# RWKV stage: the key-norm chain moved into the LoRA loop, the two norm rows given separate homes, and per-pair key normalisation spread around the first pair's vector steps

A Trainium2 kernel in raw Bass, reviewed for correctness before it was run.

## The reference

~~~python
import jax
import jax.numpy as jnp
from jax import lax
import numpy as np
D_MODEL = 1024
BATCH = 1
SEQ = 512
DEPTH = 1
HEAD_DIM = 64
N_ATT_HEADS = 8
N_RWKV_HEADS = 8
D_ATT = N_ATT_HEADS * HEAD_DIM
D_RWKV = N_RWKV_HEADS * HEAD_DIM
D_MIX = D_ATT + D_RWKV
ROPE_THETA = 500000.0
N_IDX_HEADS = 8
IDX_DIM = 32
TOPK_MAX = 256
Q_BLOCK = 128
D_DECAY_LORA = 32
D_AAA_LORA = 32
D_GATE_LORA = 64
RWKV_GN_EPS = 64e-5
N_EXPERTS = 32
TOP_K_EXPERTS = 4
D_FF_EXPERT = 1024
SWIGLU_LIMIT = 7.0
SWIGLU_ALPHA = 1.702
MOE_BLOCK = 128
RMS_EPS = 1e-6
ATT_COL_SIZES = (D_ATT, D_ATT, D_ATT, N_IDX_HEADS * IDX_DIM, IDX_DIM, N_IDX_HEADS)
RWKV_COL_SIZES = (D_RWKV, D_RWKV, D_RWKV, D_DECAY_LORA, D_AAA_LORA, D_GATE_LORA)
D_ATT_COLS = 3 * D_ATT + N_IDX_HEADS * IDX_DIM + IDX_DIM + N_IDX_HEADS
D_RWKV_COLS = 3 * D_RWKV + D_DECAY_LORA + D_AAA_LORA + D_GATE_LORA
D_IN = D_ATT_COLS + D_RWKV_COLS
kernel_name = "hybrid_dsa_rwkv7_moe_layer"
def _split_cols(z, sizes):
    return jnp.split(z, np.cumsum(sizes)[:-1].tolist(), axis=-1)
def rms_norm(x, w):
    xf = x.astype(jnp.float32)
    y = xf * lax.rsqrt(jnp.mean(xf * xf, axis=-1, keepdims=True) + RMS_EPS)
    return (y * w.astype(jnp.float32)).astype(x.dtype)
def partial_rotary(x, positions):
    d = x.shape[-1]
    rot = d // 4
    half = rot // 2
    inv_freq = ROPE_THETA ** (-jnp.arange(half, dtype=jnp.float32) / half)
    ang = positions.astype(jnp.float32)[..., None] * inv_freq
    ang = ang.reshape(ang.shape[:2] + (1,) * (x.ndim - 3) + (half,))
    cos, sin = jnp.cos(ang), jnp.sin(ang)
    xf = x.astype(jnp.float32)
    x1, x2, rest = xf[..., :half], xf[..., half:rot], xf[..., rot:]
    out = jnp.concatenate([x1 * cos - x2 * sin, x2 * cos + x1 * sin, rest], axis=-1)
    return out.astype(x.dtype)
def dsa_sparse_attention(q, k, v, iq, ik, iw):
    B, T, H, dh = q.shape
    n_sel = min(TOPK_MAX, T // 4)
    nb = T // Q_BLOCK
    idx_scale = (IDX_DIM * N_IDX_HEADS) ** -0.5
    att_scale = HEAD_DIM ** -0.5
    batch_ix = jnp.arange(B)[:, None, None]
    s_pos = jnp.arange(T)
    def to_blocks(a):
        return a.reshape((B, nb, Q_BLOCK) + a.shape[2:]).swapaxes(0, 1)
    def one_block(args):
        qb, iqb, iwb, start = args
        t_pos = start + jnp.arange(Q_BLOCK)
        dots = jnp.einsum("bqhd,bsd->bqhs", iqb, ik, preferred_element_type=jnp.float32)
        score = jnp.einsum("bqh,bqhs->bqs", iwb.astype(jnp.float32), jax.nn.relu(dots)) * idx_scale
        causal = s_pos[None, :] <= t_pos[:, None]
        score = jnp.where(causal[None], score, -jnp.inf)
        _, sel = lax.top_k(score, n_sel)
        valid = sel <= t_pos[None, :, None]
        k_sel = k[batch_ix, sel]
        v_sel = v[batch_ix, sel]
        logits = jnp.einsum("bqhd,bqkhd->bhqk", qb, k_sel, preferred_element_type=jnp.float32) * att_scale
        logits = jnp.where(valid[:, None], logits, -jnp.inf)
        p = jax.nn.softmax(logits, axis=-1)
        return jnp.einsum("bhqk,bqkhd->bqhd", p.astype(v.dtype), v_sel)
    starts = jnp.arange(nb) * Q_BLOCK
    out = lax.map(one_block, (to_blocks(q), to_blocks(iq), to_blocks(iw), starts))
    return out.swapaxes(0, 1).reshape(B, T, H, dh)
def token_shift(z, mu):
    prev = jnp.pad(z, ((0, 0), (1, 0), (0, 0)))[:, :-1]
    return z + (prev - z) * mu
def rwkv7_time_mix(r, k, v, wd, ad, gd, w0, w2, a0, a2, g2, k_k, k_a, r_k, ln_w, ln_b):
    B, T, _ = r.shape
    H, N = N_RWKV_HEADS, HEAD_DIM
    f32 = jnp.float32
    r, k, v, wd, ad, gd = (z.astype(f32) for z in (r, k, v, wd, ad, gd))
    log_w = -jax.nn.softplus(-(w0 + jnp.tanh(wd) @ w2)) - 0.5
    decay = jnp.exp(-jnp.exp(log_w))
    a = jax.nn.sigmoid(a0 + ad @ a2)
    g = jax.nn.sigmoid(gd) @ g2
    kk = (k * k_k).reshape(B, T, H, N)
    kk = kk * lax.rsqrt(jnp.maximum(jnp.sum(kk * kk, axis=-1, keepdims=True), 1e-24))
    k = k * (1.0 + (a - 1.0) * k_a)
    heads = lambda z: z.reshape(B, T, H, N)
    r, decay, k, v, a = heads(r), heads(decay), heads(k), heads(v), heads(a)
    def step(S, inp):
        r_t, w_t, k_t, v_t, kk_t, a_t = inp
        sa = jnp.einsum("bhij,bhj->bhi", S, kk_t)
        S = (S * w_t[:, :, None, :]
             - sa[..., None] * (kk_t * a_t)[:, :, None, :]
             + v_t[..., None] * k_t[:, :, None, :])
        return S, jnp.einsum("bhij,bhj->bhi", S, r_t)
    xs = tuple(z.swapaxes(0, 1) for z in (r, decay, k, v, kk, a))
    _, y = lax.scan(step, jnp.zeros((B, H, N, N), f32), xs)
    y = y.swapaxes(0, 1)
    mean = jnp.mean(y, axis=-1, keepdims=True)
    var = jnp.mean(jnp.square(y - mean), axis=-1, keepdims=True)
    y = ((y - mean) * lax.rsqrt(var + RWKV_GN_EPS)).reshape(B, T, H * N) * ln_w + ln_b
    bonus = jnp.sum(r * k * r_k, axis=-1, keepdims=True) * v
    return (y + bonus.reshape(B, T, H * N)) * g
def moe_ffn(xn, router_w, router_b, w_gu, b_gu, w_dn, b_dn):
    B, T, D = xn.shape
    n_tok = B * T
    xt = xn.reshape(n_tok, D)
    logits = (xt @ router_w + router_b).astype(jnp.float32)
    top_val, top_e = lax.top_k(logits, TOP_K_EXPERTS)
    gates = jax.nn.softmax(top_val, axis=-1)
    n_asg = n_tok * TOP_K_EXPERTS
    flat_e = top_e.reshape(n_asg)
    flat_tok = jnp.arange(n_asg, dtype=jnp.int32) // TOP_K_EXPERTS
    order = jnp.argsort(flat_e)
    se, stok, sg = flat_e[order], flat_tok[order], gates.reshape(n_asg)[order]
    counts = jnp.zeros((N_EXPERTS,), jnp.int32).at[flat_e].add(1)
    padded = (counts + MOE_BLOCK - 1) // MOE_BLOCK * MOE_BLOCK
    start = jnp.cumsum(counts) - counts
    pend = jnp.cumsum(padded)
    pstart = pend - padded
    dest = pstart[se] + (jnp.arange(n_asg, dtype=jnp.int32) - start[se])
    n_rows = (-(-n_asg // MOE_BLOCK) + N_EXPERTS) * MOE_BLOCK
    n_blk = n_rows // MOE_BLOCK
    row_tok = jnp.full((n_rows,), n_tok, jnp.int32).at[dest].set(stok)
    row_g = jnp.zeros((n_rows,), jnp.float32).at[dest].set(sg)
    blk_e = jnp.clip(jnp.searchsorted(pend, jnp.arange(n_blk) * MOE_BLOCK, side="right"), 0, N_EXPERTS - 1)
    x_pad = jnp.concatenate([xt, jnp.zeros((1, D), xt.dtype)], axis=0)
    xb = x_pad[row_tok].reshape(n_blk, MOE_BLOCK, D)
    def expert_block(args):
        xblk, e = args
        hgu = xblk @ w_gu[e] + b_gu[e]
        glu = jnp.minimum(hgu[:, :D_FF_EXPERT], SWIGLU_LIMIT)
        lin = jnp.clip(hgu[:, D_FF_EXPERT:], -SWIGLU_LIMIT, SWIGLU_LIMIT)
        act = (lin + 1.0) * glu * jax.nn.sigmoid(SWIGLU_ALPHA * glu)
        return act @ w_dn[e] + b_dn[e]
    yb = lax.map(expert_block, (xb, blk_e)).reshape(n_rows, D)
    y = jax.ops.segment_sum(yb * row_g[:, None].astype(yb.dtype), row_tok, num_segments=n_tok + 1)[:n_tok]
    return y.reshape(B, T, D)
def setup_inputs(seed: int = 0) -> dict:
    key = jax.random.key(seed)
    ks = jax.random.split(key, 24)
    f32 = jnp.float32
    L = DEPTH
    def nrm(kk, shape, scale):
        return jax.random.normal(kk, shape, f32) * scale
    return {
        "x": nrm(ks[0], (BATCH, SEQ, D_MODEL), 1.0),
        "positions": jnp.tile(jnp.arange(SEQ, dtype=jnp.int32)[None], (BATCH, 1)),
        "norm1_w": 1.0 + nrm(ks[1], (L, D_MODEL), 0.02),
        "w_in": nrm(ks[2], (L, D_MODEL, D_IN), D_MODEL ** -0.5),
        "q_norm_w": 1.0 + nrm(ks[3], (L, HEAD_DIM), 0.02),
        "k_norm_w": 1.0 + nrm(ks[4], (L, HEAD_DIM), 0.02),
        "rwkv_mu": jax.random.uniform(ks[5], (L, D_RWKV_COLS), f32),
        "rwkv_w0": jax.random.uniform(ks[6], (L, D_RWKV), f32, -5.0, 1.0),
        "rwkv_w2": nrm(ks[7], (L, D_DECAY_LORA, D_RWKV), 0.1),
        "rwkv_a0": nrm(ks[8], (L, D_RWKV), 0.1),
        "rwkv_a2": nrm(ks[9], (L, D_AAA_LORA, D_RWKV), D_AAA_LORA ** -0.5),
        "rwkv_g2": nrm(ks[10], (L, D_GATE_LORA, D_RWKV), D_GATE_LORA ** -0.5),
        "rwkv_k_k": 0.85 + nrm(ks[11], (L, D_RWKV), 0.05),
        "rwkv_k_a": 1.0 + nrm(ks[12], (L, D_RWKV), 0.05),
        "rwkv_r_k": nrm(ks[13], (L, N_RWKV_HEADS, HEAD_DIM), 0.1),
        "rwkv_ln_w": 1.0 + nrm(ks[14], (L, D_RWKV), 0.02),
        "rwkv_ln_b": nrm(ks[15], (L, D_RWKV), 0.01),
        "w_out": nrm(ks[16], (L, D_MIX, D_MODEL), D_MIX ** -0.5),
        "norm2_w": 1.0 + nrm(ks[17], (L, D_MODEL), 0.02),
        "router_w": nrm(ks[18], (L, D_MODEL, N_EXPERTS), D_MODEL ** -0.5),
        "router_b": nrm(ks[19], (L, N_EXPERTS), 0.01),
        "exp_w_gu": nrm(ks[20], (L, N_EXPERTS, D_MODEL, 2 * D_FF_EXPERT), D_MODEL ** -0.5),
        "exp_b_gu": nrm(ks[21], (L, N_EXPERTS, 2 * D_FF_EXPERT), 0.01),
        "exp_w_down": nrm(ks[22], (L, N_EXPERTS, D_FF_EXPERT, D_MODEL), D_FF_EXPERT ** -0.5),
        "exp_b_down": nrm(ks[23], (L, N_EXPERTS, D_MODEL), 0.01),
    }
def reference(x, positions, norm1_w, w_in, q_norm_w, k_norm_w, rwkv_mu, rwkv_w0, rwkv_w2,
              rwkv_a0, rwkv_a2, rwkv_g2, rwkv_k_k, rwkv_k_a, rwkv_r_k, rwkv_ln_w, rwkv_ln_b,
              w_out, norm2_w, router_w, router_b, exp_w_gu, exp_b_gu, exp_w_down, exp_b_down):
    B, T, _ = x.shape
    h = x
    for l in range(DEPTH):
        xn = rms_norm(h, norm1_w[l])
        z = xn @ w_in[l]
        att_cols, rw_cols = z[..., :D_ATT_COLS], z[..., D_ATT_COLS:]
        q, k, v, iq, ik, iw = _split_cols(att_cols, ATT_COL_SIZES)
        q = partial_rotary(rms_norm(q.reshape(B, T, N_ATT_HEADS, HEAD_DIM), q_norm_w[l]), positions)
        k = partial_rotary(rms_norm(k.reshape(B, T, N_ATT_HEADS, HEAD_DIM), k_norm_w[l]), positions)
        v = v.reshape(B, T, N_ATT_HEADS, HEAD_DIM)
        iq = partial_rotary(iq.reshape(B, T, N_IDX_HEADS, IDX_DIM), positions)
        ik = partial_rotary(ik, positions)
        att = dsa_sparse_attention(q, k, v, iq, ik, iw).reshape(B, T, D_ATT)
        rw_cols = token_shift(rw_cols, rwkv_mu[l])
        r, kr, vr, wd, ad, gd = _split_cols(rw_cols, RWKV_COL_SIZES)
        rw = rwkv7_time_mix(r, kr, vr, wd, ad, gd, rwkv_w0[l], rwkv_w2[l], rwkv_a0[l], rwkv_a2[l],
                            rwkv_g2[l], rwkv_k_k[l], rwkv_k_a[l], rwkv_r_k[l], rwkv_ln_w[l], rwkv_ln_b[l])
        h = h + jnp.concatenate([att, rw.astype(h.dtype)], axis=-1) @ w_out[l]
        h = h + moe_ffn(rms_norm(h, norm2_w[l]), router_w[l], router_b[l], exp_w_gu[l], exp_b_gu[l],
                        exp_w_down[l], exp_b_down[l]).astype(h.dtype)
    return h
_drawn_inputs = setup_inputs
def setup_inputs(seed=0):
    import zlib
    import numpy as np
    out = dict(_drawn_inputs(seed))
    spreads = {}
    factors = {'q_norm_w': 3.945,
     'k_norm_w': 3.22,
     'rwkv_ln_b': 3.236,
     'exp_b_gu': 8.0,
     'exp_b_down': 8.0}
    for name, (base, spread) in spreads.items():
        noise = np.random.default_rng([zlib.crc32(name.encode()), seed]).standard_normal(out[name].shape)
        drawn = base * np.exp(spread * noise) if base else spread * noise
        out[name] = jnp.asarray(drawn.astype(out[name].dtype))
    for name, factor in factors.items():
        out[name] = (out[name] * factor).astype(out[name].dtype)
    return out
~~~

## The kernel before

This version passed the check below.

Parts that the change does not touch are left out, as marked.

~~~python
from contextlib import ExitStack
import numpy as np
import concourse.bass as bass
from concourse import mybir
F32 = mybir.dt.float32
F32R = mybir.dt.float32r
BF16 = mybir.dt.bfloat16
I32 = mybir.dt.int32
U32 = mybir.dt.uint32
ALU = mybir.AluOpType
ACT = mybir.ActivationFunctionType
AX = mybir.AxisListType
P = 128
T, D = 512, 1024
NT, KD = T // P, D // P
HD, NH = 64, 8
DH = NH * HD
NP = DH // P
NI, DI = 8, 32
ATT_COLS = 3 * DH + NI * DI + DI + NI
LORA = 128
RW_COLS = 3 * DH + LORA
RW_TILES = RW_COLS // P
N_SEL = min(256, T // 4)
NEG = -3.0e38
OFF = -1.0e30
CH = 64
NC = T // CH
LEVELS = [1, 2, 4, 8, 16, 32]
HALF = P // 2
DECAY = float(np.exp(np.float64(-0.5)))
RMS_EPS, GN_EPS = 1e-6, 64e-5
NE, TOPE, FF = 32, 4, 1024
LIMIT, ALPHA = 7.0, 1.702
MAXB = NE + (T * TOPE) // P
NBT = MAXB + 2
WQ, WK, WV, WI = 0, DH, 2 * DH, 3 * DH
PAR_ROWS = [("norm1_w", KD), ("norm2_w", KD), ("rwkv_mu", RW_TILES), ("rwkv_w0", NP), ("rwkv_a0", NP),
# ... lines 39 to 43 left out
N_PAR = _n
# ... lines 45 to 55 left out
def memory(nc, ctx):
    m = Places()
    K = 1024
# ... lines 59 to 62 left out
    def sem(name):
        return ctx.enter_context(nc.semaphore(name))
# ... lines 65 to 83 left out
    m.bank = [ctx.enter_context(nc.psum_tensor(f"bank{i}", [P, 512], F32)) for i in range(8)]
# ... lines 85 to 115 left out
def constants(nc, m, A):
# ... lines 117 to 122 left out
    with nc.Block() as block:
# ... lines 124 to 128 left out
        def _(act):
# ... lines 130 to 134 left out
            act.dma_start(m.pos.bitcast(I32), A["positions"][0].rearrange("(t p) -> p t", p=P),
                          allow_slow_non_contiguous=True).then_inc(m.pos_loaded, 16)
            act.dma_start(m.qkw[:, 0, :], A["q_norm_w"][0].partition_broadcast(P)).then_inc(m.qkw_loaded, 16)
            act.dma_start(m.qkw[:, 1, :], A["k_norm_w"][0].partition_broadcast(P)).then_inc(m.qkw_loaded, 16)
# ... lines 139 to 142 left out
            act.wait_ge(rms_var, 1)
            nc.scalar.activation(m.rstd, m.ss, ACT.Sqrt).then_inc(rms_root, 1)
        @block.vector
        def _(dve):
            V = nc.vector
            dve.wait_ge(ss_ready, NT)
            V.tensor_scalar(m.ss, m.ss, 1.0 / D, RMS_EPS, ALU.mult, ALU.add).then_inc(rms_var, 1)
            dve.wait_ge(rms_root, 1)
            V.reciprocal(m.rstd, m.rstd).then_inc(rms_ok, 1)
            dve.wait_ge(rms_ok, 1)
            for t in range(NT):
                V.tensor_scalar(m.xh3[:, t, :], m.h3[:, t, :], m.rstd[:, t:t + 1], None, ALU.mult).then_inc(xhat_ready, 1)
        @block.gpsimd
        def _(pool):
# ... lines 157 to 189 left out
def project(nc, m, A):
    ident, bank = m.ident, m.bank
    CI = NI * DI + DI + NI
    SW = 256
# ... lines 194 to 196 left out
    TOKEN_MAJOR = 8
# ... lines 198 to 223 left out
    xhat_ready, x_up = m.xhat_ready, m_sem("x_transposed")
    xhi_ok, xlo_ok = m_sem("x_hi_ready"), m_sem("x_lo_ready")
    proj_up, proj_kept = m_sem("projection_up"), m_sem("projection_kept")
    idx_rot, idxT_up, idxT_kept = m_sem("index_rotated"), m_sem("index_transposed"), m_sem("indexT_kept")
    dot_up, relu_kept, relu_used = m_sem("dots_up"), m_sem("relu_kept"), m_sem("relu_used")
    scored, causal, taken, mask_ok = m_sem("scored"), m_sem("causal"), m_sem("keys_taken"), m_sem("mask_ready")
    ang_ready, trig_ready = m_sem("angles_ready"), m_sem("trig_ready")
    shifted = m_sem("tokens_shifted")
    qk_ss, qk_root, qk_ready, qk_up = m_sem("qk_squares"), m_sem("qk_root"), m_sem("qk_ready"), m_sem("qk_up")
    qkT_act, qkT_dve = m_sem("qkT_by_act"), m_sem("qkT_by_dve")
    dch, ach, pch = m_sem("dve_step"), m_sem("act_step"), m_sem("pool_step")
    TAIL = 1
    groups = [(n, t) for n in range(TOKEN_MAJOR) for t in range(NT if n != TAIL else 1)]
    groups += [(TOKEN_MAJOR + j // 2, j) for j in range(RW_TILES)]
    upto = [sum(1 for g in groups if g[0] <= n) for n in range(len(slices))]
    LOW_AT = {(3, 6): 9, (2, 5): 11, (2, 13): 12, (1, 4): 13, (1, 12): 14}
    DOT_TILES = [3, 2, 1]
    tailT = m.misc[0:CI - SW, 4128:4640]
    tail_up, tail_kept = m_sem("index_tail_up"), m_sem("index_tail_kept")
    half_ssq = lambda a: m.ssq[:, a * NT * NH:(a + 1) * NT * NH]
    w_dram = A["w_in"][0].rearrange("(k p) n -> p k n", p=P)
    with nc.Block() as block:
        @block.sync
        def _(sp):
            for n, (at, w) in enumerate(slices):
                if n >= 2:
                    sp.wait_ge(hi_ok, n - 1)
                    sp.wait_ge(lo_ok, n - 1)
                sp.dma_start(view(m.ring, n), w_dram[:, :, at:at + w]).then_inc(w_loaded[n % 2], 16)
        @block.gpsimd
        def _(pool):
# ... lines 255 to 264 left out
            def causal_mask(n):
                t = DOT_TILES[n]
                pool.wait_ge(taken, n + 1)
                d = m.maskb[t][:, t * P:(t + 1) * P]
                nc.gpsimd.affine_select(out=d, in_=d, compare_op=ALU.is_ge, fill=OFF, base=0,
# ... lines 270 to 287 left out
        def _(pe):
# ... lines 289 to 320 left out
            def dots(n):
                t = DOT_TILES[n]
                for h in range(NI):
# ... lines 324 to 327 left out
                    nc.tensor.matmul(bank[5 + i % 2][:, 0:(t + 1) * P], idxT[o:o + 32, h // 4, t * P:(t + 1) * P],
                                     idxT[o:o + 32, 2, 0:(t + 1) * P], start=True, stop=True).then_inc(dot_up, 1)
            for g in range(0, upto[1] + 1):
                group(g)
# ... lines 332 to 359 left out
                if i == 0:
                    pe.wait_ge(proj_kept, len(groups))
                src = (qz, kz)[i // NP]
                for t in range(NT):
                    mm = nc.tensor.transpose(bank[i][:, t * P:(t + 1) * P],
                                             src[:, t, (i % NP) * P:(i % NP + 1) * P], ident)
                mm.then_inc(qk_up, 1)
        @block.scalar
        def _(act):
            link = Chain(act, ach)
            act.wait_ge(ang_ready, 1)
            nc.scalar.activation(m.sin, m.ang, ACT.Sin)
            nc.scalar.activation(m.cos, m.ang2, ACT.Sin).then_inc(trig_ready, 1)
            def high_part(n):
                act.wait_ge(w_loaded[n % 2], 16 * (n // 2 + 1))
                if n >= 2:
                    act.wait_ge(proj_up, upto[n - 2])
                nc.scalar.activation(view(m.win_hi, n), view(m.ring, n), ACT.Copy).then_inc(hi_ok, 1)
            high_part(0)
            high_part(1)
            act.wait_ge(x_up, 1)
            for k in range(KD):
                nc.scalar.activation(x_hi[:, k, :], bank[k][:, :], ACT.Copy, scale=m.par[:, k:k + 1]).then_inc(xhi_ok, 1)
            def keep(g):
                n, j = groups[g]
# ... lines 385 to 391 left out
                else:
# ... lines 393 to 396 left out
                    nc.scalar.activation(prev[:, j % 2, :], bank[g % 4][:, :], ACT.Copy,
                                         scale=m.par[:, mu:mu + 1]).then_inc(proj_kept, 1)
            def keep_relu(n):
                t = DOT_TILES[n]
# ... lines 401 to 412 left out
            for n in range(len(slices)):
# ... lines 414 to 426 left out
                if n in (4, 6):
                    a = (n - 4) // 2
                    act.wait_ge(qk_ss, a + 1)
                    nc.scalar.activation(half_ssq(a), half_ssq(a), ACT.Sqrt).then_inc(qk_root, 1)
            for i in range(2 * NP):
                act.wait_ge(qk_up, i + 1)
# ... lines 433 to 437 left out
        def _(dve):
            V = nc.vector
# ... lines 440 to 462 left out
            V.tensor_scalar(m.ang2, m.ang2, pi_in, -pi_in, ALU.min, ALU.max)
            V.tensor_scalar(m.ang, m.ang, pi_in, -pi_in, ALU.min, ALU.max).then_inc(ang_ready, 1)
            def low_part(n):
                dve.wait_ge(hi_ok, n + 1)
# ... lines 467 to 476 left out
            sin = m.sin.rearrange("p (t f) -> p t f", t=NT)
            def rotate(z, heads, half, step, r):
                shape = [P, NT, heads, half]
                c = cos[:, :, 0:8:step].unsqueeze(2).to_broadcast(shape)
# ... lines 481 to 532 left out
            for n, t in enumerate(DOT_TILES):
# ... lines 534 to 547 left out
                for step in range(N_SEL // 8):
# ... lines 549 to 551 left out
                    link(V.match_replace(out=score[t], in_to_replace=m.m8, in_values=score[t], imm_value=NEG))
                V.tensor_scalar(m.maskb[t], score[t], NEG, OFF, ALU.is_gt, ALU.mult).then_inc(taken, 1)
                if n == 0:
                    low_part(10)
# ... lines 556 to 561 left out
def attention(nc, m, A):
# ... lines 563 to 565 left out
    NU = len(units)
# ... lines 567 to 569 left out
    SB, TB, OB = bank[0:3], bank[3:5], bank[5:7]
# ... lines 571 to 574 left out
    with nc.Block() as block:
        @block.tensor
        def _(pe):
            def scores(u):
# ... lines 579 to 582 left out
                nc.tensor.matmul(SB[u % 3][:, 0:(t + 1) * P], qT[o:o + HD, h // 2, t * P:(t + 1) * P],
                                 kT[o:o + HD, h // 2, 0:(t + 1) * P], start=True, stop=True).then_inc(logits_up, 1)
            def transposes(u):
                t, h = units[u]
# ... lines 587 to 611 left out
        def _(dve):
            V = nc.vector
            link = Chain(dve, dch)
            def scale(u):
                t, h = units[u]
                dve.wait_ge(exp_done, u + 1)
                V.reciprocal(m.rsum[:, u:u + 1], m.rsum[:, u:u + 1]).then_inc(rec, 1)
                dve.wait_ge(rec, u + 1)
                p = prob[:, u % 3, 0:(t + 1) * P]
                V.tensor_scalar(p, p, m.rsum[:, u:u + 1], None, ALU.mult).then_inc(scaled, 1)
            for u in range(NU + 1):
                if u < NU:
# ... lines 624 to 629 left out
                    dve.wait_ge(masked, u + 1)
                    V.tensor_reduce(m.nmx[:, u:u + 1], lg, AX.X, ALU.max, negate=True).then_inc(maxed, 1)
                if u >= 1:
                    scale(u - 1)
        @block.scalar
        def _(act):
# ... lines 636 to 642 left out
            def keep_out(t):
                act.wait_ge(pv_done, NH * (t + 1))
                nc.scalar.activation(m.xT[:, 0:NP, t * P:(t + 1) * P],
                                     OB[t % 2][:, :].rearrange("p (c t) -> p c t", c=NP),
                                     ACT.Copy).then_inc(att_kept, 1)
            for u in range(NU + 4):
                if u < NU:
# ... lines 650 to 653 left out
                    nc.scalar.activation(prob[:, u % 3, 0:(t + 1) * P], logit[:, u % 3, 0:(t + 1) * P], ACT.Exp,
                                         bias=m.nmx[:, u:u + 1], accum_out=m.rsum[:, u:u + 1]).then_inc(exp_done, 1)
                if 2 <= u < NU + 2:
                    keep_probT(u - 2)
# ... lines 658 to 667 left out
def rwkv(nc, m, A):
# ... lines 669 to 674 left out
    KV = area(m.w, 4096, 2048, "p (c j n) -> p c j n", c=NC, j=NP)
    betaE_tok = area(m.w, 6144, 2048, "p (t n) -> p t n", t=NT)
    RB = area(m.w, 8192, 4096, "p (h t) -> p h t", h=NH)
    S = area(m.w, 12288, (NC + 1) * NP * HD, "p (c j n) -> p c j n", c=NC + 1, j=NP)
    nSA = area(m.w, 14592, 2048, "p (t n) -> p t n", t=NT)
    lora_w = m.w[:, 16640:17152]
    L = area(m.xh, 0, 2048, "p (j t) -> p j t", j=NP)
    a = area(m.xh, 2048, 2048, "p (j t) -> p j t", j=NP)
    kk = area(m.ring, 0, 2048, "p (j t) -> p j t", j=NP)
    sq = area(m.ring, 2048, 2048, "p (j t) -> p j t", j=NP)
    norm = m.w[0:NH, 16640:17152]
    keepmask = m.ring[:, 6144:6656]
    LT, AK, Tm, TT, RK = (area(m.ring, 2048 + 1024 * i, 1024, "p (h t) -> p h t", h=2) for i in (0, 1, 2, 3, 5))
    Pm = area(m.ring, 6144, 512, "p (h t) -> p h t", h=2)
    W1 = area(m.ring, 6656, 512, "p (h t n) -> p h t n", h=2, t=NT)
    g = area(m.misc, 0, 2048, "p (j t) -> p j t", j=NP)
    Dd, kapE, betaE, tmp = m.misc[:, 2048:2560], m.misc[:, 2560:3072], m.misc[:, 3072:3584], m.misc[:, 5120:5632]
    al_tok, kapE_tok, v_tok = (area(m.misc, 3584 + 512 * i, 512, "p (t n) -> p t n", t=NT) for i in range(3))
    LTm = [Dd, tmp]
    omka = m.nmx[:, 0:NP]
    ysq = area(m.xh, 0, 2048, "p (j t) -> p j t", j=NP)
    m.wo = m.ring[:, :].rearrange("p (k n) -> p k n", k=KD)
    sem = m.sem
    lora_loaded, lora_act = sem("lora_w_loaded"), sem("lora_inputs_ready")
    up = sem("rwkv_product_up")
    by_act, by_dve = sem("rwkv_taken_by_act"), sem("rwkv_taken_by_dve")
    rate_ok, sq_ok, n2_max, n2_root, inverted = (sem(n) for n in (
        "rates_summed", "kk_squared", "kk_norm_floored", "kk_norm_root", "norms_inverted"))
    decay_ok, inv_ok, rk_ok, vec_ok = sem("decay_ready"), sem("inverse_decay_ready"), sem("rk_ready"), sem("pair_vectors_ready")
    lvl_ok, tt_ok = sem("level_masked"), sem("first_inverse_ready")
    dch, pch, ach = sem("rwkv_dve_step"), sem("rwkv_pool_step"), sem("rwkv_act_step")
    sa_up, sa_ok, ds_up, base_ok, s_ok = (sem(n) for n in (
        "removed_up", "removed_ready", "state_change_up", "state_base_ready", "state_ready"))
    y_up, y_ok, gn_up, gn_ctr, gn_sq, gn_root, scaled = (sem(n) for n in (
        "y_up", "y_ready", "gn_product_up", "gn_centred", "gn_squared", "gn_root", "mix_scaled"))
    m.wo_loaded = sem("w_out_loaded")
    made = [(("lora", p, x), "act") for p in range(NP) for x in "wag"] + [(("n2",), "dve")]
    made += [(("inv", p), "dve") for p in range(NP)]
    for p in range(NP):
        made += [((n, p), "act") for n in ("vT", "alT", "kapT", "betT")] + [(("bonus", p), "dve")]
        made += [((n, p, hh), "dve") for n in ("LT", "AK", "RK", "RB") for hh in range(2)]
        made += [(("T", p, 1, hh), "dve") for hh in range(2)]
        for b in LEVELS[1:]:
            for hh in range(2):
                made += [(("TT", p, b // 2, hh), "act")] * (b > 2) + [(("P", p, b, hh), "dve")]
            made += [(("T", p, b, hh), "dve") for hh in range(2)]
        made += [(("TT", p, LEVELS[-1], hh), "act") for hh in range(2)]
        made += [(("W1", p), "act"), (("nA", p), "act"), (("U", p), "act"), (("Yv", p), "act")]
# ... lines 723 to 726 left out
    taken_sem = {"act": by_act, "dve": by_dve}
    def bk(key):
        return bank[(n_up[key] - 1) % 8]
    def wait_taken(engine, key):
        engine.wait_ge(taken_sem[taker[key]], taken[taker[key]][key])
    def firsts(x, b):
        return x.rearrange("p (t n x c) -> p t n x c", t=NT, x=2, c=b)[:, :, :, 0, :]
    with nc.Block() as block:
        @block.sync
        def _(sp):
            sp.dma_start(lora_w[0:32, :], A["rwkv_w2"][0]).then_inc(lora_loaded, 16)
            sp.dma_start(lora_w[32:64, :], A["rwkv_a2"][0]).then_inc(lora_loaded, 16)
            sp.dma_start(lora_w[64:128, :], A["rwkv_g2"][0]).then_inc(lora_loaded, 16)
            sp.wait_ge(up, n_up[("KV", NP - 1, 1)])
            sp.wait_ge(by_act, taken["act"][("Yv", NP - 1)])
            sp.dma_start(m.wo, A["w_out"][0].rearrange("(k p) n -> p k n", p=P)).then_inc(m.wo_loaded, 16)
        @block.tensor
        def _(pe):
            def begin(key):
                n = n_up[key]
                if n > 8:
                    wait_taken(pe, made[n - 9][0])
                return bk(key)
            def end(mm):
                mm.then_inc(up, 1)
            MM = nc.tensor.matmul
            pe.wait_ge(lora_loaded, 48)
            pe.wait_ge(lora_act, 1)
            for p in range(NP):
                for x, lo, hi in (("w", 0, 32), ("a", 32, 64), ("g", 64, 128)):
                    o = begin(("lora", p, x))
                    end(MM(o[:, :], lora_w[lo:hi, p * P:(p + 1) * P], zr[lo:hi, 12, :], start=True, stop=True))
            o = begin(("n2",))
            for p in range(NP):
                pe.wait_ge(sq_ok, p + 1)
                mm = MM(o[0:NH, :], m.heads[:, p, :], sq[:, p, :], start=(p == 0), stop=(p == NP - 1))
            end(mm)
            pe.wait_ge(inverted, 1)
            for p in range(NP):
                o = begin(("inv", p))
                end(MM(o[:, :], m.spread[0:NH, p * P:(p + 1) * P], norm, start=True, stop=True))
            for p in range(NP):
                pe.wait_ge(vec_ok, p + 1)
                for n, src in (("vT", zr[:, 8 + p, :]), ("alT", kk[:, p, :]), ("kapT", kapE), ("betT", betaE)):
                    o = begin((n, p))
                    for t in range(NT):
                        mm = nc.tensor.transpose(o[:, t * P:(t + 1) * P], src[:, t * P:(t + 1) * P], ident)
                    end(mm)
                o = begin(("bonus", p))
                end(MM(o[:, :], m.headsum, tmp, start=True, stop=True))
                beta, alpha, kappa, rho = a[:, p, :], kk[:, p, :], zr[:, 4 + p, :], zr[:, p, :]
# ... lines 778 to 848 left out
                for i in range(2):
# ... lines 850 to 854 left out
                    end(mm)
            pe.wait_ge(by_act, len(taken["act"]))
            pe.wait_ge(by_dve, len(taken["dve"]))
            for c in range(NC):
                r, t = slice(CH * (c % 2), CH * (c % 2 + 1)), c // 2
# ... lines 860 to 884 left out
            pe.wait_ge(y_ok, NT)
            pe.wait_ge(m.wo_loaded, 16)
            def head_sum(p):
                if p >= 2:
                    pe.wait_ge(gn_ctr, p - 1)
                MM(bank[p % 2][:, :], m.headsum, xT[:, NP + p, :], start=True, stop=True).then_inc(gn_up, 1)
            def spread_root(p):
                if p >= 2:
                    pe.wait_ge(scaled, p - 1)
                MM(bank[p % 2][:, :], m.spread[0:NH, p * P:(p + 1) * P], norm, start=True, stop=True).then_inc(gn_up, 1)
            head_sum(0)
            head_sum(1)
            out_group(nc, m, 0, range(NP))
            head_sum(2)
            head_sum(3)
            out_group(nc, m, 1, range(NP))
            pe.wait_ge(gn_ctr, NP)
            for p in range(NP):
                pe.wait_ge(gn_sq, p + 1)
                mm = MM(bank[0][0:NH, :], m.heads[:, p, :], ysq[:, p, :], start=(p == 0), stop=(p == NP - 1))
            mm.then_inc(gn_up, 1)
            out_group(nc, m, 2, range(NP))
            out_group(nc, m, 3, range(NP))
            pe.wait_ge(inverted, 2)
            spread_root(0)
            spread_root(1)
# ... lines 911 to 915 left out
        def _(pool):
            G = nc.gpsimd
            link = Chain(pool, pch)
            for p in range(NP):
                link(G.tensor_scalar(kk[:, p, :], zr[:, 4 + p, :], par("rwkv_k_k", p), None, ALU.mult))
                G.tensor_tensor(sq[:, p, :], kk[:, p, :], kk[:, p, :], ALU.mult).then_inc(sq_ok, 1)
            G.memset(S[:, 0, :, :], 0.0).then_inc(s_ok, 1)
            for p in range(NP):
                for hh in range(2):
                    wait_taken(pool, ("LT", p, hh))
                    if hh == 1:
                        pool.wait_ge(up, n_up[("bonus", p)])
                    G.tensor_tensor(LTm[hh].rearrange("p (t n) -> p t n", t=NT),
                                    LT[:, hh, :].rearrange("p (t n) -> p t n", t=NT),
                                    m.pairs.unsqueeze(1).to_broadcast([P, NT, P]), ALU.mult).then_inc(lvl_ok, 1)
                    pool.wait_ge(lvl_ok, 2 * p + hh + 1)
                    if p >= 1 and hh == 0:
                        pool.wait_ge(up, n_up[("U", p - 1)])
                    G.tensor_tensor(TT[:, hh, :].rearrange("p (t n) -> p t n", t=NT),
                                    ident.unsqueeze(1).to_broadcast([P, NT, P]),
                                    LTm[hh].rearrange("p (t n) -> p t n", t=NT), ALU.subtract).then_inc(tt_ok, 1)
            for c in range(NC - 1):
                pool.wait_ge(s_ok, c + 1)
                if c == 0:
                    pool.wait_ge(by_dve, len(taken["dve"]))
                de = m.dend.rearrange("p (j c) -> p j c", j=NP)[:, :, c:c + 1].to_broadcast([P, NP, HD])
                link(G.tensor_tensor(S[:, c + 1, :, :], S[:, c, :, :], de, ALU.mult))
                G.tensor_tensor(S[:, c + 1, :, :], S[:, c + 1, :, :], KV[:, c, :, :], ALU.add).then_inc(base_ok, 1)
        @block.scalar
        def _(act):
            C = nc.scalar.activation
            def take(key, *args, **kw):
                act.wait_ge(up, n_up[key])
                C(*args, **kw).then_inc(by_act, 1)
            C(zr[0:32, 12, :], zr[0:32, 12, :], ACT.Tanh)
            C(zr[64:128, 12, :], zr[64:128, 12, :], ACT.Sigmoid).then_inc(lora_act, 1)
            for p in range(NP):
                take(("lora", p, "w"), L[:, p, :], bk(("lora", p, "w"))[:, :], ACT.Sigmoid, bias=par("rwkv_w0", p))
                take(("lora", p, "a"), a[:, p, :], bk(("lora", p, "a"))[:, :], ACT.Sigmoid, bias=par("rwkv_a0", p))
                take(("lora", p, "g"), g[:, p, :], bk(("lora", p, "g"))[:, :], ACT.Copy)
            def decays(p):
                C(Dd, L[:, p, :], ACT.Exp, scale=-DECAY).then_inc(decay_ok, 1)
                C(L[:, p, :], L[:, p, :], ACT.Exp, scale=DECAY).then_inc(inv_ok, 1)
            act.wait_ge(n2_max, 1)
            C(norm, norm, ACT.Sqrt).then_inc(n2_root, 1)
            act.wait_ge(rate_ok, NP)
            decays(0)
            for p in range(NP):
                if p >= 1:
                    act.wait_ge(up, n_up[("KV", p - 1, 1)])
                for n, dst in (("vT", v_tok[:, :, :]), ("alT", al_tok[:, :, :]), ("kapT", kapE_tok[:, :, :]),
                               ("betT", betaE_tok[:, :, p * P:(p + 1) * P])):
                    take((n, p), dst, bk((n, p))[:, :].rearrange("p (t n) -> p t n", t=NT), ACT.Copy)
                if p < NP - 1:
                    act.wait_ge(up, n_up[("T", p, 1, 1)])
                    act.wait_ge(tt_ok, 2 * p + 2)
                    decays(p + 1)
# ... lines 973 to 975 left out
                take(("W1", p), W1, bk(("W1", p))[:, :].rearrange("p (h t n) -> p h t n", h=2, t=NT), ACT.Copy)
                take(("nA", p), nA[:, p, :], bk(("nA", p))[:, :], ACT.Copy, scale=-1.0)
                take(("U", p), nU[:, :, p * P:(p + 1) * P], bk(("U", p))[:, :].rearrange("p (t n) -> p t n", t=NT),
                     ACT.Copy, scale=-1.0)
                take(("Yv", p), xT[:, NP + p, :], bk(("Yv", p))[:, :], ACT.Copy)
            for p in range(NP):
                act.wait_ge(gn_ctr, p + 1)
                C(ysq[:, p, :], xT[:, NP + p, :], ACT.Square).then_inc(gn_sq, 1)
            act.wait_ge(gn_up, NP + 1)
            C(norm, bank[0][0:NH, :], ACT.Sqrt, scale=1.0 / HD, bias=m.eps[0:NH, 1:2]).then_inc(gn_root, 1)
        @block.vector
        def _(dve):
            V = nc.vector
            link = Chain(dve, dch)
            def take(key, ins):
                ins.then_inc(by_dve, 1)
            ka = PAR_AT["rwkv_k_a"]
            link(V.tensor_scalar(omka, m.par[:, ka:ka + NP], -1.0, 1.0, ALU.mult, ALU.add))
            link(V.memset(keepmask, 1.0))
            link(V.memset(keepmask.rearrange("p (c t) -> p c t", c=NC)[:, :, 0:1], 0.0))
            for p in range(NP):
                wait_taken(dve, ("lora", p, "a"))
                V.tensor_tensor_scan(out=L[:, p, :], data0=keepmask, data1=L[:, p, :], initial=0.0, op0=ALU.mult,
                                     op1=ALU.add).then_inc(rate_ok, 1)
                dve.wait_ge(sq_ok, p + 1)
                link(V.tensor_scalar(tmp, a[:, p, :], par("rwkv_k_a", p), omka[:, p:p + 1], ALU.mult, ALU.add))
                link(V.tensor_tensor(zr[:, 4 + p, :], zr[:, 4 + p, :], tmp, ALU.mult))
            dve.wait_ge(up, n_up[("n2",)])
            V.tensor_scalar(norm, bk(("n2",))[0:NH, :], 1e-24, None, ALU.max).then_inc(n2_max, 1)
            dve.sem_inc(by_dve, 1)
            dve.wait_ge(n2_root, 1)
            V.reciprocal(norm, norm).then_inc(inverted, 1)
            for p in range(NP):
                dve.wait_ge(up, n_up[("inv", p)])
                take(("inv", p), V.tensor_tensor(kk[:, p, :], kk[:, p, :], bk(("inv", p))[:, :], ALU.mult))
            dve.wait_ge(by_dve, taken["dve"][("inv", NP - 1)])
            c3 = lambda x: x.rearrange("p (c t) -> p c t", c=NC)
            t3 = lambda x: x.rearrange("p (t n) -> p t n", t=NT)
            def vector_step(p, i):
                r, k = zr[:, p, :], zr[:, 4 + p, :]
                de = c3(Dd)[:, :, CH - 1:CH].to_broadcast([P, NC, CH])
                if i == 0:
                    link(V.tensor_tensor(a[:, p, :], a[:, p, :], kk[:, p, :], ALU.mult))
                elif i == 1:
                    dve.wait_ge(decay_ok, p + 1)
                    link(V.scalar_tensor_tensor(out=tmp, in0=k, scalar=par("rwkv_r_k", p), in1=r, op0=ALU.mult,
                                                op1=ALU.mult))
# ... lines 1023 to 1027 left out
                elif i == 4:
                    dve.wait_ge(inv_ok, p + 1)
                    link(V.tensor_tensor(k, k, L[:, p, :], ALU.mult))
                elif i == 5:
                    link(V.tensor_tensor(a[:, p, :], a[:, p, :], L[:, p, :], ALU.mult))
                elif i == 6:
                    V.tensor_tensor(c3(kapE), c3(k), de, ALU.mult)
                elif i == 7:
                    V.tensor_copy(m.dend.rearrange("p (j c) -> p j c", j=NP)[:, p, :].unsqueeze(2), c3(Dd)[:, :, CH - 1:CH])
                    V.tensor_tensor(c3(betaE), c3(a[:, p, :]), de, ALU.mult).then_inc(vec_ok, 1)
            for i in range(8):
                vector_step(0, i)
            for p in range(NP):
                v = zr[:, 8 + p, :]
                dve.wait_ge(up, n_up[("bonus", p)])
                take(("bonus", p), V.tensor_tensor(v, bk(("bonus", p))[:, :], v, ALU.mult))
                for n, dst, mask in (("LT", LT, m.strict), ("AK", AK, m.strict), ("RK", RK, m.incl), ("RB", None, m.incl)):
                    for hh in range(2):
                        dve.wait_ge(up, n_up[(n, p, hh)])
                        o = RB[:, 2 * p + hh, :] if dst is None else dst[:, hh, :]
                        take((n, p, hh), V.tensor_tensor(t3(o), t3(bk((n, p, hh))[:, :]),
                                                         mask.unsqueeze(1).to_broadcast([P, NT, P]), ALU.mult))
                for hh in range(2):
                    key = ("T", p, 1, hh)
                    dve.wait_ge(up, n_up[key])
                    take(key, V.tensor_tensor(t3(Tm[:, hh, :]), ident.unsqueeze(1).to_broadcast([P, NT, P]),
                                              t3(bk(key)[:, :]), ALU.subtract))
                for b in LEVELS[1:]:
                    first = 4 * LEVELS.index(b) - 8
                    for hh in range(2):
                        key = ("P", p, b, hh)
                        dve.wait_ge(up, n_up[key])
                        take(key, V.tensor_tensor(t3(Pm[:, hh, 0:NT * HALF]), t3(bk(key)[:, 0:NT * HALF]),
                                                  m.level[b].unsqueeze(1).to_broadcast([P, NT, HALF]), ALU.mult))
                        if p < NP - 1 and 0 <= first + hh < 8:
                            vector_step(p + 1, first + hh)
                    for hh in range(2):
                        key = ("T", p, b, hh)
                        dve.wait_ge(up, n_up[key])
                        x = firsts(Tm[:, hh, :], b)
                        take(key, V.tensor_tensor(x, x, bk(key)[:, 0:NT * HALF].rearrange(
# ... lines 1069 to 1071 left out
                for i in range(2):
                    key = ("KV", p, i)
                    dve.wait_ge(up, n_up[key])
                    take(key, V.tensor_copy(KV[:, i:NC:2, p, :],
                                            bk(key)[:, 0:NT * HD].rearrange("p (c n) -> p c n", c=NT)))
            dve.wait_ge(by_act, len(taken["act"]))
            for c in range(NC):
                r, t = slice(CH * (c % 2), CH * (c % 2 + 1)), c // 2
# ... lines 1080 to 1095 left out
            for p in range(NP):
                y = xT[:, NP + p, :]
                dve.wait_ge(gn_up, p + 1)
                V.scalar_tensor_tensor(out=y, in0=bank[p % 2][:, :], scalar=-1.0 / HD, in1=y, op0=ALU.mult,
                                       op1=ALU.add).then_inc(gn_ctr, 1)
            for p in range(NP):
                y, v = xT[:, NP + p, :], zr[:, 8 + p, :]
                dve.wait_ge(gn_sq, p + 1)
                V.scalar_tensor_tensor(out=y, in0=y, scalar=par("rwkv_ln_w", p), in1=g[:, p, :], op0=ALU.mult, op1=ALU.mult)
                link(V.scalar_tensor_tensor(out=v, in0=v, scalar=par("rwkv_ln_b", p), in1=g[:, p, :], op0=ALU.add,
                                            op1=ALU.mult))
            dve.wait_ge(gn_root, 1)
            V.reciprocal(norm, norm).then_inc(inverted, 1)
            for p in range(NP):
                y = xT[:, NP + p, :]
                dve.wait_ge(gn_up, NP + 2 + p)
                V.tensor_tensor(y, y, bank[p % 2][:, :], ALU.mult).then_inc(scaled, 1)
                dve.wait_ge(scaled, p + 1)
                link(V.tensor_tensor(y, y, zr[:, 8 + p, :], ALU.add))
def route(nc, m, A):
    bank, ident, xT, h3, xh3 = m.bank, m.ident, m.xT, m.h3, m.xh3
    m.bias = m.misc[:, 3072:4608].bitcast(BF16)
# ... lines 1118 to 1135 left out
    OH = w[:, 1024:1536].rearrange("p (t k e) -> p t k e", t=NT, k=TOPE)
    prod = w[:, 1536:2048].rearrange("p (t k e) -> p t k e", t=NT, k=TOPE)
    M = w[:, 2048:2176].rearrange("p (t e) -> p t e", t=NT)
# ... lines 1139 to 1163 left out
    with nc.Block() as block:
# ... lines 1165 to 1175 left out
        def _(pool):
            G = nc.gpsimd
# ... lines 1178 to 1196 left out
        def _(pe):
            MM = nc.tensor.matmul
# ... lines 1199 to 1225 left out
        def _(act):
# ... lines 1227 to 1229 left out
            act.wait_ge(var_ok, 1)
            nc.scalar.activation(m.rstd, m.ss, ACT.Sqrt).then_inc(root_ok, 1)
            act.wait_ge(x_up, 1)
            n2 = PAR_AT["norm2_w"]
            for k in range(0, KD, 2):
                nc.scalar.activation(xT[:, k, :], bank[k][:, :], ACT.Copy, scale=m.par[:, n2 + k:n2 + k + 1]).then_inc(xa, 1)
            for t in range(NT):
                act.wait_ge(xn_ok, t + 1)
# ... lines 1238 to 1246 left out
        def _(dve):
            V = nc.vector
# ... lines 1249 to 1258 left out
            for t in range(NT):
                V.tensor_scalar(xh3[:, t, :], h3[:, t, :], m.rstd[:, t:t + 1], None, ALU.mult).then_inc(xh_ok, 1)
            dve.wait_ge(x_up, 1)
            n2 = PAR_AT["norm2_w"]
            for k in range(1, KD, 2):
                V.tensor_scalar(xT[:, k, :], bank[k][:, :], m.par[:, n2 + k:n2 + k + 1], None, ALU.mult).then_inc(xv, 1)
            dve.wait_ge(n2_in, 16)
            for t in range(NT):
# ... lines 1267 to 1274 left out
            for t in range(NT):
                link(V.max(out=top[:, t, :], in_=lg[:, t, :]))
                link(V.max_index(out=topi[:, t, :], in_max=top[:, t, :], in_values=lg[:, t, :]))
            V.tensor_scalar(nv0, top[:, :, 0], -1.0, None, ALU.mult).then_inc(v0_ok, 1)
            link(V.tensor_copy(topf, topi))
            dve.wait_ge(iota_ok, 1)
# ... lines 1281 to 1320 left out
def experts(nc, m, A, out):
    bank, ident, h3, raw4 = m.bank, m.ident, m.h3, m.raw4
    NS = 12
# ... lines 1324 to 1357 left out
    with nc.Block() as block:
# ... lines 1359 to 1380 left out
        def _(pe):
            MM = nc.tensor.matmul
# ... lines 1383 to 1403 left out
            def scatter(i, before):
# ... lines 1405 to 1407 left out
                MM(bank[6 + i % 2][:, :], place[:, i // 2, :], yb[0][:, c], start=True, stop=False)
                MM(bank[6 + i % 2][:, :], place[:, i // 2, :], yb[1][:, c], start=False, stop=True).then_inc(add_up, 1)
            def passes(outs, stationary, w, c0, q, first=False):
                for j, o in enumerate(outs):
# ... lines 1412 to 1475 left out
        def _(act):
            C = nc.scalar.activation
# ... lines 1478 to 1494 left out
            def sigmoid(i, before):
                act.wait_ge(glu_ok, before + (i + 1))
                c = slice(i * 512, (i + 1) * 512)
                C(sig[:, c], glu[:, c], ACT.Sigmoid, scale=ALPHA).then_inc(sig_ok, 1)
            high_part(0, 0)
            high_part(1, 0)
# ... lines 1501 to 1528 left out
        def _(dve):
            V = nc.vector
# ... lines 1531 to 1560 left out
            with dve.Fori(0, n) as b:
# ... lines 1562 to 1577 left out
                def clip_glu(i):
                    dve.wait_ge(h_up, b * 4 + (2 * i + 1))
                    V.tensor_scalar(glu[:, half[i]], bank[i][:, :], LIMIT, None, ALU.min).then_inc(glu_ok, 1)
                def clip_linear(i):
                    dve.wait_ge(h_up, b * 4 + (2 * i + 2))
                    V.tensor_scalar(lin[:, half[i]], bank[2 + i][:, :], LIMIT, -LIMIT, ALU.min, ALU.max).then_inc(lin_ok, 1)
                    dve.wait_ge(glu_ok, b * 2 + (i + 1))
                    dve.wait_ge(lin_ok, b * 2 + (i + 1))
# ... lines 1586 to 1628 left out
_INS = ["x", "positions", "norm1_w", "w_in", "q_norm_w", "k_norm_w", "rwkv_mu", "rwkv_w0", "rwkv_w2", "rwkv_a0",
        "rwkv_a2", "rwkv_g2", "rwkv_k_k", "rwkv_k_a", "rwkv_r_k", "rwkv_ln_w", "rwkv_ln_b", "w_out", "norm2_w",
        "router_w", "router_b", "exp_w_gu", "exp_b_gu", "exp_w_down", "exp_b_down"]
def kernel(**inputs):
# ... lines 1633 to 1636 left out
    for name in _INS:
        a = np.ascontiguousarray(inputs[name])
        arrays[f"in_{name}"] = a
        args[name] = nc.dram_tensor(f"in_{name}", a.shape, mybir.dt.from_np(a.dtype), kind="ExternalInput").ap()
    out = nc.dram_tensor("out_0", (1, T, D), F32, kind="ExternalOutput").ap()
# ... lines 1642 to 1644 left out
~~~

## The change

The squared-key sum, its square root and its reciprocal are produced halfway through the LoRA products, so that the cross-engine chain overlaps the remaining LoRA work. Only the first head pair's keys are normalised before that pair's vector steps, which lets the tensor engine start its transposes sooner; the other three pairs follow. The key-norm and group-norm rows move off the LoRA weight area, into ring and misc space that is free at those moments. Semaphores and chains that nothing uses are removed.

~~~diff
--- before.py
+++ after.py
@@ -230,9 +230,9 @@
     ang_ready, trig_ready = m_sem("angles_ready"), m_sem("trig_ready")
     shifted = m_sem("tokens_shifted")
     qk_ss, qk_root, qk_ready, qk_up = m_sem("qk_squares"), m_sem("qk_root"), m_sem("qk_ready"), m_sem("qk_up")
     qkT_act, qkT_dve = m_sem("qkT_by_act"), m_sem("qkT_by_dve")
-    dch, ach, pch = m_sem("dve_step"), m_sem("act_step"), m_sem("pool_step")
+    dch, pch = m_sem("dve_step"), m_sem("pool_step")
     TAIL = 1
     groups = [(n, t) for n in range(TOKEN_MAJOR) for t in range(NT if n != TAIL else 1)]
     groups += [(TOKEN_MAJOR + j // 2, j) for j in range(RW_TILES)]
     upto = [sum(1 for g in groups if g[0] <= n) for n in range(len(slices))]
@@ -365,9 +365,8 @@
                                              src[:, t, (i % NP) * P:(i % NP + 1) * P], ident)
                 mm.then_inc(qk_up, 1)
         @block.scalar
         def _(act):
-            link = Chain(act, ach)
             act.wait_ge(ang_ready, 1)
             nc.scalar.activation(m.sin, m.ang, ACT.Sin)
             nc.scalar.activation(m.cos, m.ang2, ACT.Sin).then_inc(trig_ready, 1)
             def high_part(n):
@@ -681,9 +680,9 @@
     L = area(m.xh, 0, 2048, "p (j t) -> p j t", j=NP)
     a = area(m.xh, 2048, 2048, "p (j t) -> p j t", j=NP)
     kk = area(m.ring, 0, 2048, "p (j t) -> p j t", j=NP)
     sq = area(m.ring, 2048, 2048, "p (j t) -> p j t", j=NP)
-    norm = m.w[0:NH, 16640:17152]
+    kk_norm, gn_norm = m.ring[0:NH, 4096:4608], m.misc[0:NH, 3072:3584]
     keepmask = m.ring[:, 6144:6656]
     LT, AK, Tm, TT, RK = (area(m.ring, 2048 + 1024 * i, 1024, "p (h t) -> p h t", h=2) for i in (0, 1, 2, 3, 5))
     Pm = area(m.ring, 6144, 512, "p (h t) -> p h t", h=2)
     W1 = area(m.ring, 6656, 512, "p (h t n) -> p h t n", h=2, t=NT)
@@ -699,17 +698,18 @@
     up = sem("rwkv_product_up")
     by_act, by_dve = sem("rwkv_taken_by_act"), sem("rwkv_taken_by_dve")
     rate_ok, sq_ok, n2_max, n2_root, inverted = (sem(n) for n in (
         "rates_summed", "kk_squared", "kk_norm_floored", "kk_norm_root", "norms_inverted"))
-    decay_ok, inv_ok, rk_ok, vec_ok = sem("decay_ready"), sem("inverse_decay_ready"), sem("rk_ready"), sem("pair_vectors_ready")
+    decay_ok, inv_ok, vec_ok = sem("decay_ready"), sem("inverse_decay_ready"), sem("pair_vectors_ready")
     lvl_ok, tt_ok = sem("level_masked"), sem("first_inverse_ready")
-    dch, pch, ach = sem("rwkv_dve_step"), sem("rwkv_pool_step"), sem("rwkv_act_step")
+    dch, pch = sem("rwkv_dve_step"), sem("rwkv_pool_step")
     sa_up, sa_ok, ds_up, base_ok, s_ok = (sem(n) for n in (
         "removed_up", "removed_ready", "state_change_up", "state_base_ready", "state_ready"))
     y_up, y_ok, gn_up, gn_ctr, gn_sq, gn_root, scaled = (sem(n) for n in (
         "y_up", "y_ready", "gn_product_up", "gn_centred", "gn_squared", "gn_root", "mix_scaled"))
     m.wo_loaded = sem("w_out_loaded")
-    made = [(("lora", p, x), "act") for p in range(NP) for x in "wag"] + [(("n2",), "dve")]
+    made = [(("lora", p, x), "act") for p in range(NP) for x in "wag"]
+    made.insert(3 * NP // 2, (("n2",), "dve"))
     made += [(("inv", p), "dve") for p in range(NP)]
     for p in range(NP):
         made += [((n, p), "act") for n in ("vT", "alT", "kapT", "betT")] + [(("bonus", p), "dve")]
         made += [((n, p, hh), "dve") for n in ("LT", "AK", "RK", "RB") for hh in range(2)]
@@ -752,20 +752,21 @@
             MM = nc.tensor.matmul
             pe.wait_ge(lora_loaded, 48)
             pe.wait_ge(lora_act, 1)
             for p in range(NP):
+                if p == NP // 2:
+                    o = begin(("n2",))
+                    for j in range(NP):
+                        pe.wait_ge(sq_ok, j + 1)
+                        mm = MM(o[0:NH, :], m.heads[:, j, :], sq[:, j, :], start=(j == 0), stop=(j == NP - 1))
+                    end(mm)
                 for x, lo, hi in (("w", 0, 32), ("a", 32, 64), ("g", 64, 128)):
                     o = begin(("lora", p, x))
                     end(MM(o[:, :], lora_w[lo:hi, p * P:(p + 1) * P], zr[lo:hi, 12, :], start=True, stop=True))
-            o = begin(("n2",))
-            for p in range(NP):
-                pe.wait_ge(sq_ok, p + 1)
-                mm = MM(o[0:NH, :], m.heads[:, p, :], sq[:, p, :], start=(p == 0), stop=(p == NP - 1))
-            end(mm)
             pe.wait_ge(inverted, 1)
             for p in range(NP):
                 o = begin(("inv", p))
-                end(MM(o[:, :], m.spread[0:NH, p * P:(p + 1) * P], norm, start=True, stop=True))
+                end(MM(o[:, :], m.spread[0:NH, p * P:(p + 1) * P], kk_norm, start=True, stop=True))
             for p in range(NP):
                 pe.wait_ge(vec_ok, p + 1)
                 for n, src in (("vT", zr[:, 8 + p, :]), ("alT", kk[:, p, :]), ("kapT", kapE), ("betT", betaE)):
                     o = begin((n, p))
@@ -890,9 +891,9 @@
                 MM(bank[p % 2][:, :], m.headsum, xT[:, NP + p, :], start=True, stop=True).then_inc(gn_up, 1)
             def spread_root(p):
                 if p >= 2:
                     pe.wait_ge(scaled, p - 1)
-                MM(bank[p % 2][:, :], m.spread[0:NH, p * P:(p + 1) * P], norm, start=True, stop=True).then_inc(gn_up, 1)
+                MM(bank[p % 2][:, :], m.spread[0:NH, p * P:(p + 1) * P], gn_norm, start=True, stop=True).then_inc(gn_up, 1)
             head_sum(0)
             head_sum(1)
             out_group(nc, m, 0, range(NP))
             head_sum(2)
@@ -949,16 +950,17 @@
                 C(*args, **kw).then_inc(by_act, 1)
             C(zr[0:32, 12, :], zr[0:32, 12, :], ACT.Tanh)
             C(zr[64:128, 12, :], zr[64:128, 12, :], ACT.Sigmoid).then_inc(lora_act, 1)
             for p in range(NP):
+                if p == NP // 2:
+                    act.wait_ge(n2_max, 1)
+                    C(kk_norm, kk_norm, ACT.Sqrt).then_inc(n2_root, 1)
                 take(("lora", p, "w"), L[:, p, :], bk(("lora", p, "w"))[:, :], ACT.Sigmoid, bias=par("rwkv_w0", p))
                 take(("lora", p, "a"), a[:, p, :], bk(("lora", p, "a"))[:, :], ACT.Sigmoid, bias=par("rwkv_a0", p))
                 take(("lora", p, "g"), g[:, p, :], bk(("lora", p, "g"))[:, :], ACT.Copy)
             def decays(p):
                 C(Dd, L[:, p, :], ACT.Exp, scale=-DECAY).then_inc(decay_ok, 1)
                 C(L[:, p, :], L[:, p, :], ACT.Exp, scale=DECAY).then_inc(inv_ok, 1)
-            act.wait_ge(n2_max, 1)
-            C(norm, norm, ACT.Sqrt).then_inc(n2_root, 1)
             act.wait_ge(rate_ok, NP)
             decays(0)
             for p in range(NP):
                 if p >= 1:
@@ -981,9 +983,9 @@
             for p in range(NP):
                 act.wait_ge(gn_ctr, p + 1)
                 C(ysq[:, p, :], xT[:, NP + p, :], ACT.Square).then_inc(gn_sq, 1)
             act.wait_ge(gn_up, NP + 1)
-            C(norm, bank[0][0:NH, :], ACT.Sqrt, scale=1.0 / HD, bias=m.eps[0:NH, 1:2]).then_inc(gn_root, 1)
+            C(gn_norm, bank[0][0:NH, :], ACT.Sqrt, scale=1.0 / HD, bias=m.eps[0:NH, 1:2]).then_inc(gn_root, 1)
         @block.vector
         def _(dve):
             V = nc.vector
             link = Chain(dve, dch)
@@ -993,23 +995,25 @@
             link(V.tensor_scalar(omka, m.par[:, ka:ka + NP], -1.0, 1.0, ALU.mult, ALU.add))
             link(V.memset(keepmask, 1.0))
             link(V.memset(keepmask.rearrange("p (c t) -> p c t", c=NC)[:, :, 0:1], 0.0))
             for p in range(NP):
+                if p == NP // 2:
+                    dve.wait_ge(up, n_up[("n2",)])
+                    V.tensor_scalar(kk_norm, bk(("n2",))[0:NH, :], 1e-24, None, ALU.max).then_inc(n2_max, 1)
+                    dve.sem_inc(by_dve, 1)
+                    dve.wait_ge(n2_root, 1)
+                    V.reciprocal(kk_norm, kk_norm).then_inc(inverted, 1)
                 wait_taken(dve, ("lora", p, "a"))
                 V.tensor_tensor_scan(out=L[:, p, :], data0=keepmask, data1=L[:, p, :], initial=0.0, op0=ALU.mult,
                                      op1=ALU.add).then_inc(rate_ok, 1)
                 dve.wait_ge(sq_ok, p + 1)
                 link(V.tensor_scalar(tmp, a[:, p, :], par("rwkv_k_a", p), omka[:, p:p + 1], ALU.mult, ALU.add))
                 link(V.tensor_tensor(zr[:, 4 + p, :], zr[:, 4 + p, :], tmp, ALU.mult))
-            dve.wait_ge(up, n_up[("n2",)])
-            V.tensor_scalar(norm, bk(("n2",))[0:NH, :], 1e-24, None, ALU.max).then_inc(n2_max, 1)
-            dve.sem_inc(by_dve, 1)
-            dve.wait_ge(n2_root, 1)
-            V.reciprocal(norm, norm).then_inc(inverted, 1)
-            for p in range(NP):
+            def norm_kk(p):
                 dve.wait_ge(up, n_up[("inv", p)])
                 take(("inv", p), V.tensor_tensor(kk[:, p, :], kk[:, p, :], bk(("inv", p))[:, :], ALU.mult))
-            dve.wait_ge(by_dve, taken["dve"][("inv", NP - 1)])
+                wait_taken(dve, ("inv", p))
+            norm_kk(0)
             c3 = lambda x: x.rearrange("p (c t) -> p c t", c=NC)
             t3 = lambda x: x.rearrange("p (t n) -> p t n", t=NT)
             def vector_step(p, i):
                 r, k = zr[:, p, :], zr[:, 4 + p, :]
@@ -1036,8 +1040,10 @@
                     V.tensor_copy(m.dend.rearrange("p (j c) -> p j c", j=NP)[:, p, :].unsqueeze(2), c3(Dd)[:, :, CH - 1:CH])
                     V.tensor_tensor(c3(betaE), c3(a[:, p, :]), de, ALU.mult).then_inc(vec_ok, 1)
             for i in range(8):
                 vector_step(0, i)
+            for p in range(1, NP):
+                norm_kk(p)
             for p in range(NP):
                 v = zr[:, 8 + p, :]
                 dve.wait_ge(up, n_up[("bonus", p)])
                 take(("bonus", p), V.tensor_tensor(v, bk(("bonus", p))[:, :], v, ALU.mult))
@@ -1104,9 +1110,9 @@
                 V.scalar_tensor_tensor(out=y, in0=y, scalar=par("rwkv_ln_w", p), in1=g[:, p, :], op0=ALU.mult, op1=ALU.mult)
                 link(V.scalar_tensor_tensor(out=v, in0=v, scalar=par("rwkv_ln_b", p), in1=g[:, p, :], op0=ALU.add,
                                             op1=ALU.mult))
             dve.wait_ge(gn_root, 1)
-            V.reciprocal(norm, norm).then_inc(inverted, 1)
+            V.reciprocal(gn_norm, gn_norm).then_inc(inverted, 1)
             for p in range(NP):
                 y = xT[:, NP + p, :]
                 dve.wait_ge(gn_up, NP + 2 + p)
                 V.tensor_tensor(y, y, bank[p % 2][:, :], ALU.mult).then_inc(scaled, 1)
~~~

## The check

The check is the build for the chip, then a run in the instruction-level simulator with its race detector on. The run must end, and the outputs must be finite and agree with the reference within bounds. The ways it can end:

A. it passes
B. a data race: two accesses to the same memory (SBUF, PSUM or DRAM) that nothing orders, a PSUM bank conflict among them
C. a semaphore race: a wait that different increments can meet, or an increment or clear that is not ordered with a wait and can change what the wait sees
D. deadlock or hang: instructions wait on each other for ever, whether the build finds the cycle, the simulator stops, or the run times out
E. NaN or inf turns up in an output or on the way
F. wrong values: finite, but they differ from the reference by more than the check allows
G. a read of memory that was never written or still holds another tile's data, or an access out of bounds
H. the build refuses the kernel: no space, an operand or instruction that the hardware rules do not allow, or a check of the builder such as low-precision accumulation
I. the chip stops the program with an error

## The review, before the run

**Product order and PSUM banks.** NP is 4, so `made.insert(3 * NP // 2, ...)` puts `("n2",)` at index 6. The PE issues it at `p == NP // 2`, after six LoRA products, so list and program agree.
- Numbering: n2 is product 7 (bank 6), LoRA 2 is 8 to 10 (banks 7, 0, 1), LoRA 3 is 11 to 13 (banks 2 to 4). The four `inv` products are 14 to 17 (banks 5, 6, 7, 0).
- `begin` makes product n wait for `made[n - 9]`. inv 0 waits for LoRA 1 g, inv 1 for n2, inv 2 for LoRA 2 w, inv 3 for LoRA 2 a. Each is the last owner of that bank.
- Bonus 0 is product 22 (bank 5) and waits for inv 0. LT(0,0) is product 23 (bank 6) and waits for inv 1. These match.

**Place of least trust: `dve.sem_inc(by_dve, 1)`.** It is a sequencer increment with no completion behind it. The Trainium skill's PSUM page warns that such an increment may fire while the engine instruction is still running. Bank 6 is now reused by inv 1, only eight products after n2, so the increment alone would not protect the read of n2.

The PE, however, passes `pe.wait_ge(inverted, 1)` before any `inv`. `inverted` follows the reciprocal, which waits for `n2_root`. That comes from the ACT after `n2_max`, which is attached to the `tensor_scalar` that reads bank 6. The read is ordered.

**Count of `by_dve`.** n2 is 1, inv 0 to 3 are 2 to 5, bonus 0 is 6. The DVE issues them in that order even with `vector_step(0, i)` between inv 0 and inv 1, since vector steps do not touch `by_dve`. `by_act` is unaffected, because the Sqrt increments `n2_root` only.

**Deadlock.** The PE's n2 waits for `sq_ok` 1 to 4, which the pool raises with no earlier cross-engine wait. The ACT takes LoRA 0 and 1, then waits for `n2_max`. The DVE finishes pairs 0 and 1, then waits for `up` 7.

The PE's later LoRA products need only LoRA 0 and 1 taken, since product 13 waits for `made[4]`. `decays(0)` waits for four scans, all issued before `norm_kk(0)`. While the DVE runs pair 0's steps, the PE needs only inv 0 for the bonus, and later products wait for `norm_kk(1)` onward, which need `up` at most 17. There is no cycle.

**`kk_norm` at `m.ring[0:NH, 4096:4608]`.** It lies outside `kk` (0:2048), `sq` (2048:4096) and `keepmask` (6144:6656), and overlaps the first half of `Tm`. The first `Tm` write waits for `("T", 0, 1, 0)`, which the PE makes after all `inv` matmuls, so the last read precedes it. The writers go DVE, ACT, DVE through `n2_max` and `n2_root`. Leaving `lora_w` is required, since LoRA 2 and 3 still read those weights.

**`gn_norm` at `m.misc[0:NH, 3072:3584]`.** This is `betaE`, whose last reader is the `betT` transpose of pair 3. The ACT writes it after `gn_up` 5, which the same PE raises much later. `m.bias` takes this space only in `route`, a later block. The pool here reads `zr` from an earlier block with no wait, so blocks are separated.

**Key data.** `norm_kk(p)` writes `kk[:, p, :]` after the DVE has passed `sq_ok` p + 1 for every pair, so the pool's reads are done. `wait_taken(dve, ("inv", p))` closes the same-engine read-after-write before `vector_step(p, 0)`. Pairs 1 to 3 are all normalised before the loop that calls `vector_step(p + 1, ...)`.

**Other checks.**
- `inverted` still counts 1 then 2.
- Both new rows are fully written, 8 by 512, before they are read.
- The arithmetic is unchanged.
- `rk_ok`, `ach` and the ACT `link` have no use in the visible lines. A use in an omitted line would fail the build, which is the small remaining doubt.

A 0.93, B 0.025, C 0.01, D 0.01, E 0.003, F 0.007, G 0.005, H 0.009, I 0.001

Forecast: A

## The result

The version passed the check.

## Why

The change passes because each moved step keeps an ordering that a wait in the code supplies, and because both new homes are free when used.

**The list of products.** Bank numbers and reuse waits are taken from `made`, so the list must match the order in which the PE issues. `made.insert(3 * NP // 2, (("n2",), "dve"))` puts n2 at index 6. The PE issues it at `p == NP // 2`, after two pairs of three LoRA products, so it is product 7 in both. Had the PE code moved without the list, the key `("n2",)` would have kept number 13. Both engines would still have used one bank for it, bank 4, but the DVE would have waited for `up` 13 instead of 7, and the `up` numbers of the LoRA products of pairs 2 and 3 would have been one short of their place in the order of issue.

**The home of `kk_norm`.** The old row, `m.w[0:NH, 16640:17152]`, lies on `lora_w`. That was harmless while n2 followed every LoRA product. Now nothing orders the reads of `lora_w[lo:hi, ...]` by pairs 2 and 3 before the row is written, so keeping the old place could have clobbered eight rows of `rwkv_w2` before their last use.

Columns 4096:4608 of the ring lie beyond `kk` and `sq` and short of `keepmask`. They are the first half of `Tm`. `Tm` is first written after `up` reaches `("T", 0, 1, 0)`, which the PE issues after all four `inv` matmuls have read the row.

**The home of `gn_norm`.** The group-norm row could not share that ring slot, because `m.wo` covers the whole ring and holds `w_out` by then. `m.misc[0:NH, 3072:3584]` is `betaE`, which ends exactly where `al_tok` begins. In the visible code the last reader of `betaE` is the `betT` transpose of pair 3. The ACT writes after `act.wait_ge(gn_up, NP + 1)`, raised much later by the same PE.

**The reuse of bank 6.** n2 and inv 1 share it. The increment `dve.sem_inc(by_dve, 1)` is not attached to the instruction that reads the bank. The order comes from another chain: that read raises `n2_max`, the ACT raises `n2_root`, the DVE's reciprocal raises `inverted`, and the PE passes `pe.wait_ge(inverted, 1)` before any `inv`. Issuing the `inv` products ahead of that wait would have left the bank's reuse resting on the bare increment, and they would also have read an unfinished row.

**The split normalisation.** The old single wait for the last `inv` covered all pairs. The new `wait_taken(dve, ("inv", p))` covers one pair each time. `norm_kk(0)` precedes `vector_step(0, i)`, and the loop over `range(1, NP)` precedes every `vector_step(p + 1, ...)`. Without the wait, `vector_step(0, 0)` would have read `kk[:, 0, :]` straight after the write with nothing between them.

**No cycle.** At the middle of the loop the ACT waits for the DVE's `n2_max`, the DVE waits for the PE's product 7, and the PE waits only for `sq_ok` from the pool. Product 7 needs no bank to be freed. Putting n2 after a product that needs pair 2's results taken by the ACT would have closed a loop, since the ACT takes those only after `n2_max`.

**What the evidence does not settle.** One passing run decides the result but tests none of the slips above; they are not run. The lines left out, among them part of the state loop and the code that numbers the products, were not traced. Nothing shows whether the version is faster: the Sqrt now sits between Sigmoids.

## On a chip

The pass leaves open whether timing on a chip brings out something the simulator does not model around `dve.sem_inc(by_dve, 1)`: the Trainium skill's PSUM page says a sequencer increment is not a completion signal, though in the code the `inverted` chain orders bank 6 without it. It also leaves the accuracy of the Sqrt table on the chip untested, which the ScalarE page advises measuring; no chip run is shown.

## The review in hindsight

The forecast was right. The deciding step was to distrust the bare increment and look for the ordering elsewhere: "The PE, however, passes `pe.wait_ge(inverted, 1)` before any `inv`." Counting n2 as product 7 and inv 1 as product 15 located the bank that needed this.

One remark there is misleading. "Bank 6 is now reused by inv 1, only eight products after n2" reads as if the change shortened the distance. With eight banks used in turn, every product's bank comes back after eight. In the version before, n2 was product 13 and its bank came back at product 21, the `betT` transpose of pair 0, also behind the wait on `inverted`. The wait on `inverted` protects the bank in both versions.

The review also cleared `gn_norm` without saying why the ring slot could not serve twice. The `w_out` load over the whole ring is the reason it could not. Neither point affects the forecast.

## What to carry to other kernels

When a step is moved earlier, list what still reads the memory it writes: a scratch row that was free after the last reader may be live at the new position. Where bank numbers come from an ordered list, move the list entry and the issuing code together and count both. A semaphore increment issued by the sequencer, with no wait or explicit drain in front of it that covers the work, is not a completion signal, so find what really orders the reuse. When one wait for all items becomes a wait for each, check that every first use stands behind its own wait.
